# A change to a kernel

A Trainium2 kernel in raw Bass. Each change is traced through the code before it is run; then its result is given, and at the end why.

## The inputs

From the reference program:

~~~python
D_MODEL = 1024
BATCH = 1
SEQ = 512
DEPTH = 2
RW_HEADS = 8
RW_HEAD_DIM = 64
RW_WIDTH = RW_HEADS * RW_HEAD_DIM
RW_DECAY_RANK = 64
RW_ICLR_RANK = 64
RW_GATE_RANK = 128
RW_COLS = 3 * RW_WIDTH + RW_DECAY_RANK + RW_ICLR_RANK + RW_GATE_RANK
RW_GN_EPS = 64e-5
RET_HEADS = 4
RET_QK_DIM = 64
RET_V_DIM = 128
RET_QK_WIDTH = RET_HEADS * RET_QK_DIM
RET_V_WIDTH = RET_HEADS * RET_V_DIM
RET_COLS = 2 * RET_QK_WIDTH + 2 * RET_V_WIDTH
RET_CHUNK = 128
ROPE_BASE = 10000.0
SG_GROUPS = 4
SG_CHUNK = 128
SG_WIDTH = 512
SG_GROUP_DIM = SG_WIDTH // SG_GROUPS
SG_COLS = 2 * SG_WIDTH
N_BRANCH = 3
BRANCH_WIDTH = 512
GATE_COLS = N_BRANCH * D_MODEL
IN_COLS = RW_COLS + RET_COLS + SG_COLS + GATE_COLS
D_FF = 2816
CONV_WIDTH = 3
EPS = 1e-6
N_HEADS = 4
HEAD_DIM = 64
BR_WIDTH = N_HEADS * HEAD_DIM
N_BRANCH_2 = 5
N_MEM = 256
ROPE_THETA = 10000.0
Q_BLOCK = 128
DSA_TOPK_MAX = 256
IDX_HEADS = 4
IDX_DIM = 32
KV_LATENT = 128
NSA_KV_DIM = 64
CMP_LEN = 32
CMP_STRIDE = 16
def setup_inputs(seed=0):
    out = dict(first_inputs(seed))
    for name, value in second_inputs(seed + 1).items():
        if name != "x":
            out[name + "_2"] = value
    return out
def setup_inputs(seed=0):
    import zlib
    import numpy as np
    out = dict(_drawn_inputs(seed))
    spreads = {}
    factors = {'rw_w_up': 8.0,
     'rw_a0': 4.8,
     'rw_k_k': 4.971,
     'rw_k_a': 4.233,
     'rw_lnx_g': 4.426,
     'rw_lnx_b': 8.0,
     'sg_ln_g': 5.07,
     'sg_ln_b': 8.0,
     'ffn_conv_b': 3.88,
     'norm_g_2': 3.821,
     'kv_norm_2': 8.0,
     'nsa_pe_k_2': 8.0,
     'nsa_pe_v_2': 3.962,
     'nsa_wc1_k_2': 2.726,
     'nsa_wc2_k_2': 2.73,
     'mem_norm_2': 8.0,
     'final_norm_2': 2.788}
    for name, (base, spread) in spreads.items():
        noise = np.random.default_rng([zlib.crc32(name.encode()), seed]).standard_normal(out[name].shape)
        drawn = base * np.exp(spread * noise) if base else spread * noise
        out[name] = jnp.asarray(drawn.astype(out[name].dtype))
    for name, factor in factors.items():
        out[name] = (out[name] * factor).astype(out[name].dtype)
    return out
~~~

## The kernel

This version passes the check below. Parts that the changes do not touch are left out, as marked.

~~~python
from contextlib import ExitStack, contextmanager
import numpy as np
import concourse.bass as bass
import concourse.mybir as mybir
F32 = mybir.dt.float32
F32R = mybir.dt.float32r
I32 = mybir.dt.int32
ALU = mybir.AluOpType
ACT = mybir.ActivationFunctionType
AX = mybir.AxisListType
P = 128
T = 512
D = 1024
KD = D // P
DEPTH = 2
CH = 128
# ... lines 17 to 25 left out
DECAY_RATE = float(np.exp(-0.5))
# ... lines 27 to 61 left out
def constants1b():
# ... lines 63 to 75 left out
    pos = np.arange(T) % CH
# ... lines 77 to 83 left out
    half = width // 2
# ... lines 85 to 99 left out
    def settle(self):
        self.engine.wait_ge(self.sem, self.n)
# ... lines 102 to 112 left out
    sems = {name: stack.enter_context(nc.semaphore(f"{name}_{side}")) for name in names if not (landed and name in LANDED)}
# ... lines 114 to 128 left out
def stream(sp, sems, core, unit, count, blocks=KD, ring=RING, freed="split", ahead=False):
# ... lines 130 to 154 left out
def three_passes(pe, bank, core, half, h_ready=None):
# ... lines 156 to 158 left out
        mm = block_passes(pe, bank, core, half, k, core.hh[:, k, :], core.hl[:, k, :], k == 0, k == KD - 1)
# ... lines 160 to 164 left out
def project(pe, sems, core, count, h_ready=None):
# ... lines 166 to 169 left out
        three_passes(pe, core.banks[s][:, :], core, s % 2, h_ready).then_inc(sems["projected"], 1)
# ... lines 171 to 184 left out
def sum_tile(dve, sems, core, d):
# ... lines 186 to 189 left out
    dve.tensor_tensor(total, total, core.squares[:, d % 2, :], ALU.add).then_inc(sems["summed"], 1)
# ... lines 191 to 208 left out
def spread_root(pe, sems, core, first=0, bank=7):
    for c in range(NCH):
        mm = pe.matmul(core.banks[bank][:, c * CH:(c + 1) * CH], core.by_token[:, first + c:first + c + 1].to_broadcast([P, P]),
                       core.eye[:, :], start=True, stop=True)
    mm.then_inc(sems["spread"], 1)
OPENING = ["spread", "root_ready", "u_rounded", "u_split"]
def opening_round(act, sems, core, gain, high):
    for k in range(KD):
# ... lines 217 to 220 left out
        if k == 3:
            act.wait_ge(sems["spread"], 1)
            act.copy(core.root[:, :], core.banks[7][:, :]).then_inc(sems["root_ready"], 1)
# ... lines 224 to 236 left out
def norm_scale(dve, sems, own, x, root, gain, out, tiles=KD):
# ... lines 238 to 244 left out
def norm_raw(dve, sems, core, gain, tmp, k):
# ... lines 246 to 249 left out
def norm_high(act, sems, core, tmp, k):
    act.wait_ge(sems["raw"], k + 1)
    act.copy(core.hh[:, k, :], tmp[:, k % 4, :]).then_inc(sems["h_rounded"], 1)
def norm_low(dve, sems, core, tmp, k):
# ... lines 254 to 260 left out
A_TILE = RW_TILES
# ... lines 262 to 280 left out
def rwkv(nc, core, layer, b, units, loads, y, landed):
    par, small, con, banks = core.par, core.small, core.con, core.banks
    x_flat = core.x[:, :, :].rearrange("p a t -> p (a t)")
    p, rate, gate, bonus, tok, staging = b["p_rw"], b["C"], b["D"], b["F"], b["tok"], b["staging"]
    decay, lw = b["B"], p[:, A_TILE:A_TILE + 4, :]
    b_flat = decay[:, :, :].rearrange("p a t -> p (a t)")
    r, k, v = (p[:, 4 * n:4 * n + 4, :] for n in range(3))
    kk, grow, tmp = core.x[:, 0:4, :], core.x[:, 4:8, :], y
# ... lines 289 to 333 left out
    with phase(nc, *LANDED, "projected", "evacuated", "scaled", "mixed", "rounded", "split", *NORM, *OPENING, "params", "x_spilled",
# ... lines 335 to 337 left out
               "own", "own_act", landed=landed) as (block, sems):
# ... lines 339 to 360 left out
        def _(pe):
            def tile_block(s, kb):
# ... lines 363 to 374 left out
                if kb == KD - 1:
                    mm.then_inc(sems["projected"], 1)
# ... lines 377 to 384 left out
            def product(j, lhsT, rhs):
# ... lines 386 to 389 left out
                pe.matmul(banks[2 + j % 6][:, :], lhsT, rhs, start=True, stop=True).then_inc(sems["prep_mm"], 1)
            def lora_product(j):
                lo, m = 64 * (j % 2), j // 2
                product(j, lora[lo:lo + 64, m * P:(m + 1) * P], p[lo:lo + 64, 12, :])
            spread_root(pe, sems, core)
            for s in range(RW_TILES):
                for kb in range(KD):
                    tile_block(s, kb)
                if s == 3:
                    pe.wait_ge(sems["params"], 16 * len(loads))
                    pe.wait_ge(sems["hidden"], 2)
# ... lines 401 to 536 left out
            for g in range(GROUPS):
# ... lines 538 to 546 left out
                turn(g, 1, 0, rate).then_inc(sems["tok_mm"], 1)
# ... lines 548 to 583 left out
        def _(act):
# ... lines 585 to 587 left out
            def step(s):
                act.wait_ge(sems["projected"], s + 1)
# ... lines 590 to 597 left out
                else:
                    if s >= RW_TILES + 2:
                        act.wait_ge(sems[f"spilled{s % 2}"], 16 * ((s - RW_TILES) // 2))
                    act.copy(staging[:, s % 2, :], banks[s % 2][:, :]).then_inc(sems["evacuated"], 1)
            def product(j):
                m = j // 2 if j < 8 else j % 4
                act.wait_ge(sems["prep_mm"], j + 1)
                bank = banks[2 + j % 6][:, :]
                if j < 8 and j % 2 == 0:
                    done = act.activation(lw[:, m, :], bank, ACT.Sigmoid, bias=col("w0", m))
                elif j < 8:
                    done = act.activation(rate[:, m, :], bank, ACT.Sigmoid, bias=col("a0", m))
                else:
                    done = act.copy(gate[:, m, :], bank)
                done.then_inc(sems["prep_out"], 1)
            for s in range(RW_TILES):
# ... lines 614 to 617 left out
                if s == 1:
                    act.wait_ge(sems["mixed"], 1)
                    act.activation(p[0:64, 12, :], p[0:64, 12, :], ACT.Tanh).then_inc(sems["hidden"], 1)
                    act.wait_ge(sems["mixed"], 2)
                    act.activation(p[:, 13, :], p[:, 13, :], ACT.Sigmoid).then_inc(sems["hidden"], 1)
# ... lines 623 to 628 left out
                if s == 6:
                    act.wait_ge(sems["prep_out"], 8)
                    for m in range(4):
                        act.activation(tmp[:, m, :], rate[:, m, :], ACT.Identity, bias=one_less_ka[:, m:m + 1], scale=col("k_a", m))\
                            .then_inc(sems["key_factor"], 1)
                    act.wait_ge(sems["x_spilled"], 16)
                    act.wait_ge(sems["mixed"], 6)
                    for m in range(4):
                        act.activation(grow[:, m, :], k[:, m, :], ACT.Square, scale=col("k_k", m)).then_inc(sems["keys_squared"], 1)
# ... lines 638 to 654 stand in the diff
                    step(at[0])
                    at[0] += 1
            for n in range(3):
                steps(("tail", n))
            def recur(piece):
                if piece is None:
                    return
# ... lines 662 to 665 left out
                if what == "u":
                    act.wait_ge(sems["u_mm"], c + 1)
                    act.copy(u_out.rearrange("p (k i) n -> p k i n", k=2), in_pairs(both_banks(3, 256, P), 64)).then_inc(sems["u_out"], 1)
            for g in range(GROUPS):
                if g >= 2:
                    act.wait_ge(sems["ys_mm"], 2 * g - 2)
                for i in range(3):
                    turned = both_banks((2, 2, 1)[i], (0, 256, 0)[i], 256)
                    act.wait_ge(sems["tok_mm"], 2 * g + (1, 1, 2)[i])
                    act.copy(tok[:, g % 2, i, :].rearrange("p (k f) -> p k f", k=2), turned).then_inc(sems["tok_out"], 1)
# ... lines 676 to 679 left out
                for h in range(2):
                    act.copy(inv_t[g % 2][half(h), 4:8, :], neg_nt(g % 2)[half(1 - h), 4:8, :]).then_inc(sems["crossed"], 1)
                steps(("pair", g))
                for l in range(1, LEVELS + 1):
                    act.wait_ge(sems["x_mm"], LEVELS * g + l)
                    act.copy(xs.rearrange("p (k i) n -> p k i n", k=2), in_pairs(both_banks(2, 0, 256), 64)).then_inc(sems["x_out"], 1)
# ... lines 686 to 703 left out
        def _(dve):
            own = Own(dve, sems["own"])
# ... lines 706 to 714 left out
            for s in range(RW_TILES):
                bank = banks[s % 2][:, :]
                if s < RW_UNSCALED:
                    dve.wait_ge(sems["projected"], s + 1)
# ... lines 719 to 725 left out
                dve.scalar_tensor_tensor(out=p[:, tile, 1:], in0=banks[s % 2][:, 0:T - 1], scalar=col("mu", tile), in1=p[:, tile, 1:],
                                         op0=ALU.mult, op1=ALU.add).then_inc(sems["mixed"], 1)
# ... lines 728 to 730 left out
                if s == 5:
                    dve.wait_ge(sems["params"], 16 * len(loads))
                    dve.wait_ge(sems["prep_out"], 7)
                    for m in range(4):
                        own(dve.tensor_tensor_scan(decay[:, m, :], table("scan", T), lw[:, m, :], 0.0, ALU.mult, ALU.add))
                if s == 6:
# ... lines 737 to 744 left out
                    own(dve.tensor_tensor(by_chunk(factor)[:, :, 0:NRC - 1], by_chunk(end)[:, :, 0:NRC - 1], by_chunk(mid)[:, :, 1:NRC],
                                          ALU.add))
                    for m in range(4):
                        own(dve.tensor_tensor(chunks[m], chunks[m], mid[:, NRC * m:NRC * (m + 1)].rearrange("p (c o) -> p c o", o=1)
                                              .to_broadcast([P, NRC, RCH]), ALU.subtract))
                if s == 7:
                    own.settle()
                    own(dve.tensor_tensor(lw, decay[:, :, :], lw, ALU.subtract))
                    own.tell(sems["exponents"])
                if s == 9:
# ... lines 755 to 773 stand in the diff
                    low(at[0] + 2)
                    at[0] += 1
            own(dve.tensor_tensor(rate[:, :, :], rate[:, :, :], kk, ALU.mult))
            lows(("tail", 0))
            for m in range(4):
                dve.wait_ge(sems["prep_mm"], 17 + m)
# ... lines 780 to 792 stand in the diff
            dve.sem_inc(sems["s_ready"], 1)
            dve.sem_inc(sems["ready"], 1)
            lows(("tail", 2))
            def second_kind(bank):
                return bank[:, P:2 * P].rearrange("p (i n) -> p i n", i=2)
            def recur(piece):
                if piece is None or piece[0] == "u":
                    return
# ... lines 801 to 808 left out
                if c < NRC - 1:
                    by_kind = state.rearrange("p (k i) n -> p k i n", k=2)
                    own(dve.tensor_tensor(by_kind, by_kind, in_pairs(both_banks(3, 256, P), 64), ALU.add))
                    own.settle()
                    dve.tensor_tensor(state, state, by_chunk(factor)[:, :, c:c + 1].to_broadcast([P, 4, 64]), ALU.mult)\
# ... lines 814 to 817 left out
                dve.tensor_tensor(y[:, 2:4, t], y[:, 2:4, t], second_kind(banks[7]), ALU.add).then_inc(sems["y_out"], 1)
            for g in range(GROUPS):
# ... lines 820 to 833 left out
                dve.tensor_tensor(inv, inv, small_mask("ident64"), ALU.add).then_inc(sems["init"], 1)
# ... lines 835 to 838 left out
                dve.tensor_tensor(inv_t[s], inv_t[s], small_mask("ident64"), ALU.add).then_inc(sems["init"], 1)
# ... lines 840 to 844 left out
                for l in range(1, LEVELS + 1):
# ... lines 846 to 848 left out
                    if l < LEVELS:
# ... lines 850 to 853 left out
                        dve.tensor_tensor(by_kind, by_kind, in_pairs(both_banks(2, 256, 256), 64), ALU.add).then_inc(sems["inv_out"], 1)
# ... lines 855 to 857 left out
                    dve.tensor_tensor(inv_t[s], inv_t[s], eight(banks[2][:, :]), ALU.add).then_inc(sems["invT_out"], 1)
# ... lines 859 to 878 left out
        self.unit, self.first, self.count, self.banks, self.staging = unit, first, count, banks, staging
# ... lines 880 to 890 left out
def extra_transfers(sp, sems, core, e, begun=False):
# ... lines 892 to 903 left out
    for half in range(2):
        sp.wait_ge(sems[SPILLED[half]], 16 * ((e.count + 1 - half) // 2))
def extra_products(pe, sems, core, e, name):
    for n in range(e.pe_at, min(e.pe_at + e.blocks[name], KD * e.count)):
# ... lines 908 to 912 left out
        mm = block_passes(pe, e.bank(t)[:, :], core, t % 2, k, core.hh[:, k, :], core.hl[:, k, :], k == 0, k == KD - 1)
        if k == KD - 1:
            mm.then_inc(sems["projected"], 1)
    e.pe_at += e.blocks[name]
def extra_high(act, sems, core, e, t):
    if t < e.count:
        act.wait_ge(sems[LANDED[t % RING]], 16 * (1 + t // RING))
        if t >= 2:
            act.wait_ge(sems["projected"], t - 1)
        high_part(act, sems, core, (t % RING, KD * P), t % 2)
def extra_evacuations(act, sems, core, e, name):
    while e.act_at < e.done.get(name, 0):
        t = e.act_at
        act.wait_ge(sems["projected"], t + 1)
        if t >= 2:
            act.wait_ge(sems[SPILLED[t % 2]], 16 * (t // 2))
        act.copy(e.staging[t % 2], e.bank(t)[:, :]).then_inc(sems["evacuated"], 1)
# ... lines 930 to 942 left out
def branches(nc, core, b, y_rw, y, y_sg, e, first_gates):
    con, banks, ident, par, small = core.con_b, core.banks, core.ident, core.par, core.small_b
    p_rs, tmp, root, ws = b["p_rs"], b["tmp"], b["root"], b["ws"]
# ... lines 946 to 954 left out
    with phase(nc, *EXTRA, "tables", "qk_landed", "v_landed", "sv_landed", "su_landed", "g_landed", "small_landed", "mean_mm",
# ... lines 956 to 975 left out
        def _(pe):
# ... lines 977 to 1030 left out
            for c in range(NCH):
# ... lines 1032 to 1034 left out
                if c < NCH - 1:
                    for h in range(4):
                        m, lo = h // 2, 64 * (h % 2)
# ... lines 1038 to 1042 left out
                for half in range(2):
                    for m in range(2):
                        h, lo = 2 * m + half, 64 * half
# ... lines 1046 to 1059 left out
            for h in range(4):
                pe.wait_ge(sems["squared"], h + 1)
                pe.matmul(banks[sum_banks[h]][:, :], core.ones[:, :], tmp[:, h, :], start=True, stop=True).then_inc(sems["summed"], 1)
# ... lines 1063 to 1086 left out
        def _(act):
# ... lines 1088 to 1095 left out
            for m in range(4):
                act.wait_ge(sems["var_mm"], m + 1)
                act.activation(root[:, m, :], banks[m][:, :], ACT.Ln, bias=core.eps[:, 1:2], scale=1.0 / 64).then_inc(sems["rw_read"], 1)
            act.wait_ge(sems["rw_read"], 4)
            for m in range(4):
                act.activation(root[:, m, :], root[:, m, :], ACT.Exp, scale=-0.5).then_inc(sems["rw_rooted"], 1)
            taken("variances")
            for c in range(NCH):
                act.wait_ge(sems["v_mm"], c + 1)
                act.copy(b["vt"][:, c, :], banks[(5, 7)[c % 2]][:, :]).then_inc(sems["v_out"], 1)
# ... lines 1106 to 1113 left out
            for c in range(NCH):
                for half in range(2):
                    act.wait_ge(sems["y_mm"], 2 * c + half + 1)
                    act.copy(y[:, half::2, c * CH:(c + 1) * CH], wide(banks[(1, 7)[half]][:, 0:256], 2)).then_inc(sems["y_out"], 1)
                taken(("y", c))
            act.wait_ge(sems["g_landed"], 16)
            act.activation(g, g, ACT.Silu).then_inc(sems["gated"], 1)
# ... lines 1121 to 1127 left out
            act.activation(core.root[:, :], core.root[:, :], ACT.Exp, scale=-0.5).then_inc(sems["sg_rooted"], 1)
            act.wait_ge(sems["sum_read"], 4)
            act.activation(root[:, :, :], root[:, :, :], ACT.Exp, scale=-0.5).then_inc(sems["rooted"], 1)
            taken("sums")
            for c in range(NCH):
                act.wait_ge(sems["sg_t_mm"], c + 1)
                act.copy(b["vt"][:, c, :], banks[(1, 7)[c % 2]][:, :]).then_inc(sems["sg_t_out"], 1)
            taken("turned")
        @block.vector
        def _(dve):
            own = Own(dve, sems["own"])
            scale = 64 ** -0.5
# ... lines 1140 to 1151 left out
            for m in range(4):
# ... lines 1153 to 1156 left out
                dve.tensor_tensor(root[:, m, :], tmp[:, m, :], tmp[:, m, :], ALU.mult).then_inc(sems["centred"], 1)
# ... lines 1158 to 1162 left out
            for m in range(4):
# ... lines 1164 to 1171 left out
                dve.tensor_tensor(y_rw[:, m, :], tmp[:, m, :], b["D"][:, m, :], ALU.mult).then_inc(sems["rw_done"], 1)
# ... lines 1173 to 1212 left out
            for h in range(4):
                dve.tensor_tensor(tmp[:, h, :], y[:, h, :], y[:, h, :], ALU.mult).then_inc(sems["squared"], 1)
# ... lines 1215 to 1219 left out
            for m in range(4):
                dve.tensor_scalar(sg_v[:, m, :], sg_v[:, m, :], par_at("ln_b", m), None, ALU.add).then_inc(sems["sg_normed"], 1)
# ... lines 1222 to 1232 left out
def merge(nc, core, layer, gates, branch, out_units, ys, highs, lows, blocks, merged, gate, part, following, stored, reload, loads=()):
    n_br = len(ys)
    kept = stored.shape[2]
    own = n_br - kept
    per = own + 1
    count = KD * per
    banks, x = core.banks, core.x
# ... lines 1240 to 1243 left out
    with nc.sbuf_tensor(f"squares{core.count}", [P, 3, T], F32) as core.squares, \
# ... lines 1245 to 1349 left out
                act.wait_ge(sems["projected"], d + 1)
# ... lines 1351 to 1355 left out
        def _(dve):
# ... lines 1357 to 1371 left out
            for n in range(count):
# ... lines 1373 to 1382 left out
                for s in range(n_br):
# ... lines 1384 to 1390 left out
                    if s:
# ... lines 1392 to 1394 left out
                        dve.tensor_tensor(merged[:, d, :], merged[:, d, :], part[:, s % 2, :], ALU.add).then_inc(sems["added"], 1)
# ... lines 1396 to 1398 left out
            for d in range(KD):
                dve.wait_ge(sems["projected"], d + 1)
                dve.tensor_tensor(x[:, d, :], x[:, d, :], banks[d % 3][:, :], ALU.add).then_inc(sems["x_added"], 1)
# ... lines 1402 to 1407 left out
def ffn(nc, core, up_units, down_units, conv, high, low, landed, following, loads, rope=None, final=None):
    par, banks, x = core.par, core.banks, core.x
# ... lines 1410 to 1413 left out
    with nc.sbuf_tensor(f"squares{core.count}", [P, 3, T], F32) as core.squares, \
# ... lines 1415 to 1425 left out
        def _(sp):
            stream(sp, sems, core, up_units, count, ahead=True)
            for n in range(count, total):
# ... lines 1429 to 1431 left out
                if rope is not None and n == count + RING - 1:
                    sp.wait_ge(sems["projected"], count)
# ... lines 1434 to 1466 left out
        def _(act):
            opening_round(act, sems, core, gain, core.hh)
            def high_weights(n):
                if n < total:
                    act.wait_ge(sems[LANDED[n % RING]], 16 * (1 + n // RING))
                    act.copy(core.wh[:, n % 2, 0:width(n)], place(n)).then_inc(sems["rounded"], 1)
            def silu(j):
                act.wait_ge(sems["evacuated"], 2 * j + 1)
                act.activation(conv[:, 2 * j % 4, :], conv[:, 2 * j % 4, :], ACT.Silu).then_inc(sems["silu"], 1)
# ... lines 1476 to 1478 left out
            for n in range(count):
                j = n // 2
                act.wait_ge(sems["projected"], n + 1)
# ... lines 1482 to 1508 left out
        def _(dve):
            own = Own(dve, sems["own"])
# ... lines 1511 to 1523 left out
            for n in range(count):
                bank, c = banks[n % 4], conv[:, n % 4, :]
                dve.wait_ge(sems["projected"], n + 1)
# ... lines 1527 to 1532 left out
                dve.scalar_tensor_tensor(out=c[:, 2:], in0=bank[:, 0:T - 2], scalar=tap(0, n), in1=c[:, 2:],
                                         op0=ALU.mult, op1=ALU.add).then_inc(sems["evacuated"], 1)
# ... lines 1535 to 1540 left out
            for m, (d, half) in enumerate(DOWN_ORDER):
                dve.wait_ge(sems["down_mm"], m + 1)
                if half:
                    dve.tensor_tensor(x[:, d, :], x[:, d, :], down_bank(d), ALU.add).then_inc(sems["added"], 1)
# ... lines 1545 to 1577 left out
def split_weights(nc, core, blocks=KD):
    core.count = core.count + 1
    with nc.sbuf_tensor(f"weights_high{core.count}", [P, 2, blocks * P], F32R) as core.wh, \
            nc.sbuf_tensor(f"weights_low{core.count}", [P, 2, blocks * P], F32R) as core.wl:
        yield
def block1_layer(nc, core, layer, w, positions):
    with ExitStack() as outer:
        def buf(stack, name, shape, dt=F32):
            return stack.enter_context(nc.sbuf_tensor(f"{name}{layer}", [P] + shape, dt))
        core.hh, core.hl = buf(outer, "h_high1", [KD, T], F32R), buf(outer, "h_low1", [KD, T], F32R)
# ... lines 1588 to 1590 left out
        core.con = buf(outer, "con1_sb", [NCONST1])
# ... lines 1592 to 1627 left out
        with split_weights(nc, core, 12), nc.sbuf_tensor(f"y_high1{layer}", [P, 12, T], F32R) as y_high, \
                nc.sbuf_tensor(f"y_low1{layer}", [P, 12, T], F32R) as y_low, nc.sbuf_tensor(f"gate1{layer}", [P, 4, T], F32) as gate, \
                nc.sbuf_tensor(f"stored1{layer}", [P, 2, 1, T], F32) as stored:
# ... lines 1631 to 1634 left out
    with nc.sbuf_tensor(f"h_high2{layer}", [P, KD, T], F32R) as core.hh, nc.sbuf_tensor(f"h_low2{layer}", [P, KD, T], F32R) as core.hl, \
            nc.sbuf_tensor(f"ffn_high{layer}", [P, FFN_TILES, T], F32R) as f_high, nc.sbuf_tensor(f"ffn_low{layer}", [P, FFN_TILES, T], F32R) as f_low, \
            nc.sbuf_tensor(f"conv{layer}", [P, 4, T], F32) as conv, split_weights(nc, core, DOWN):
# ... lines 1638 to 1695 left out
N_MEM = 256
CMP_LEN, CMP_STRIDE = 32, 16
N_CMP = (T - CMP_LEN) // CMP_STRIDE + 1
# ... lines 1699 to 1726 left out
class RopeTables:
    def __init__(self, nc, w, positions, at):
        def placed(name, shape, dt, tile):
# ... lines 1730 to 1757 left out
        own(dve.scalar_tensor_tensor(out=a, in0=t, scalar=-(high, middle, low)[m - 6], in1=a, op0=ALU.mult, op1=ALU.add))
# ... lines 1759 to 1788 left out
def final_sum(dve, sems, f, d):
# ... lines 1790 to 1793 left out
    dve.tensor_tensor(total, total, f.squares[:, d % 2, :], ALU.add).then_inc(sems["summed_f"], 1)
# ... lines 1795 to 1802 left out
def final_root(act, sems, core):
    act.wait_ge(sems["scaled_f"], 1)
    act.activation(core.by_token[:, 2 * NCH:3 * NCH], core.by_token[:, 2 * NCH:3 * NCH], ACT.Sqrt, bias=core.eps[:, 0:1], scale=1.0 / D)\
# ... lines 1806 to 1822 left out
def project2(nc, core, units, b, p, gain, tmp, u_high, u_low, loads, landed, last_gain=None):
    con, small, par, banks, tables = b["con"], core.small, core.par, core.banks, b["tables"]
# ... lines 1825 to 1832 left out
    turning += [(ka[:, m, :], 32, 0, P) for m in range(2)]
    swaps = [rows // half for _, half, _, rows in turning]
    f, fa, lf = b["tm_s"][:, :, FOX_F:FOX_F + 4], b["f_abs"], b["f_log"]
    x_flat = core.x[:, :, :].rearrange("p a t -> p (a t)")
    mem = x_flat[:, 0:KD * N_MEM].rearrange("p (k n) -> p k n", k=KD)
    wm, w1 = x_flat[:, KD * N_MEM:2 * KD * N_MEM], x_flat
    half_w = KD * N_MEM
    turn, mem_tmp = tmp[:, 0:2, :], tmp[:, 2:4, :].rearrange("p a (c n) -> p (a c) n", c=2)
# ... lines 1841 to 1852 stand in the diff
            if n < UNSCALED:
                engine.wait_ge(sems["scaled"], n + 1)
            else:
                engine.wait_ge(sems["evacuated"], n - UNSCALED + 1)
        @block.sync
        def _(sp):
            def spill():
# ... lines 1860 to 1877 left out
            for n in range(RING, count):
# ... lines 1879 to 1902 left out
                if n == 27:
                    sp.wait_ge(sems["mk_mm"], 1)
                    sp.dma_start(wm, b["wm_dram"][:, half_w:2 * half_w]).then_inc(sems["wv_landed"], 16)
                if n == 30:
                    sp.wait_ge(sems["mv_mm"], 1)
                    sp.dma_start(w1, b["w1_dram"]).then_inc(sems["w1_landed"], 16)
# ... lines 1909 to 1912 left out
        def _(pe):
# ... lines 1914 to 1916 left out
                                   mem[:, k, :], start=(k == 0), stop=(k == KD - 1))
                return mm
            def values(name, done):
                for i in range(4):
                    for m in range(2):
                        mm = pe.transpose(banks[6 + i // 2][:, (i % 2) * 256 + m * P:(i % 2) * 256 + (m + 1) * P],
                                          p[:, tl[name] + m, i * P:(i + 1) * P], core.eye[:, :])
# ... lines 1924 to 1932 stand in the diff
                if n == 2:
                    await_tile(pe, "idx_k")
                    for i in range(4):
                        mm = pe.transpose(banks[4][:, i * P:(i + 1) * P], tile("idx_k")[:, i * P:(i + 1) * P], core.eye[:, :])
                    mm.then_inc(sems["sc_mm"], 1)
                if n == 5:
                    pe.wait_ge(sems["params"], 16 * len(loads))
                if n == 8:
# ... lines 1941 to 1943 left out
                    pe.matmul(banks[6][:, :], core.ones[:, :], tmp[:, 2, :], start=True, stop=True).then_inc(sems["ckv_sum"], 1)
# ... lines 1945 to 1964 left out
                if n == 19:
                    pe.wait_ge(sems["sc_out"], 1)
                    await_tile(pe, "vs_vw")
                    for i in range(4):
                        mm = pe.transpose(banks[4][:, i * P:(i + 1) * P], tile("vs_vw")[:, i * P:(i + 1) * P], core.eye[:, :])
# ... lines 1970 to 1978 left out
                if n == 21:
                    pe.wait_ge(sems["mem_inverted"], 1)
                    pe.wait_ge(sems["vs_out"], 1)
                    for c in range(2):
                        mm = pe.matmul(banks[4][:, c * P:(c + 1) * P], mem_root[:, c:c + 1].to_broadcast([P, P]), core.eye[:, :],
                                       start=True, stop=True)
                    mm.then_inc(sems["mem_spread"], 1)
                if n == 23:
                    pe.wait_ge(sems["mem_normed"], KD)
                    pe.wait_ge(sems["wk_landed"], 16)
                    memory_keys(0)
                    memory_keys(1).then_inc(sems["mk_mm"], 1)
                if n == 26:
# ... lines 1992 to 1998 left out
                    mm.then_inc(sems["mv_mm"], 1)
                if n == 30:
                    pe.wait_ge(sems["placed"], 1)
                    pe.wait_ge(sems["w1_landed"], 16)
                if n in (30, 31):
                    for j in range(CMP_LEN // 2 * (n - 30), CMP_LEN // 2 * (n - 29)):
                        compressed(j)
                if n == 32:
# ... lines 2007 to 2014 stand in the diff
                    pe.matmul(banks[7][:, 0:N_CMP], small[:, SMALL2["w2_k"]:SMALL2["w2_k"] + P], hidden[:, 0, 0:N_CMP],
                              start=True, stop=True)
                    pe.matmul(banks[7][0:N_CMP, 64:128], hidden[:, 1, 0:N_CMP], small[:, SMALL2["w2_v"]:SMALL2["w2_v"] + 64],
                              start=True, stop=True).then_inc(sems["cmp_mm"], 1)
            spread_root(pe, sems, core)
            if last_gain is not None:
                spread_root(pe, sems, core, NCH, 6)
            for n in range(count):
# ... lines 2023 to 2034 left out
                mm.then_inc(sems["projected"], 1)
                beside(n)
        @block.scalar
        def _(act):
            own = Own(act, sems["own_act"])
            def beside(n):
                if n == 3:
                    act.wait_ge(sems["sc_mm"], 1)
                    act.copy(b["tm_s"][:, :, :], wide(banks[4][:, :], 4)[:, :, 32:32 + N_SCALARS]).then_inc(sems["sc_out"], 1)
                if n == 7:
                    await_tile(act, "ckv")
                    act.wait_ge(sems["normed"], KD)
                    act.activation(tmp[:, 2, :], ckv, ACT.Square).then_inc(sems["ckv_squared"], 1)
# ... lines 2048 to 2062 left out
                if n == 13:
                    for m in range(2):
                        act.wait_ge(sems["ka_mm"], m + 1)
                        act.copy(ka[:, m, :], banks[6 + m][:, :]).then_inc(sems["ka_out"], 1)
                if n == 15:
                    act.wait_ge(sems["va_mm"], 1)
                    for i in range(2):
                        own(act.copy(b["dsa_v"][:, 2 * i:2 * i + 2, :], wide(banks[6 + i][:, :], 2)))
                    own.tell(sems["va_out"])
                for at, mm, turned, done in ((17, "fv_mm", "tm_fv", "fv_out"), (19, "sv_mm", "tm_sv", "sv_out")):
                    if n == at:
                        act.wait_ge(sems[mm], 1)
                        for i in range(2):
                            own(act.copy(b[turned][:, 2 * i:2 * i + 2, :], wide(banks[6 + i][:, :], 2)))
# ... lines 2077 to 2084 left out
                if n == 20:
                    act.wait_ge(sems["vs_mm"], 1)
                    act.copy(tile("vs_vw"), banks[4][:, :]).then_inc(sems["vs_out"], 1)
                    act.wait_ge(sems["mem_sum"], KD)
                    for c in range(2):
                        act.activation(mem_root[:, c:c + 1], banks[6 + c][:, 0:1], ACT.Sqrt, bias=core.eps[:, 0:1], scale=1.0 / D)\
                            .then_inc(sems["mem_rooted"], 1)
                if n == 24:
                    act.wait_ge(sems["mk_mm"], 1)
                    act.copy(b["mem_k"][:, :, :], wide(banks[5][:, :], 2)).then_inc(sems["mk_out"], 1)
                if 25 <= n < 30:
                    z = p[:, tl[("dsa_z", "fox_z", "sb_z", "nsa_z", "mem_z")[n - 25]]:tl[("dsa_z", "fox_z", "sb_z", "nsa_z", "mem_z")[n - 25]] + 2, :]
                    if n == 25:
                        own.settle()
                        act.wait_ge(sems["evacuated"], at_order["mem_z1"] - UNSCALED + 1)
                    own(act.activation(z, z, ACT.Silu))
# ... lines 2101 to 2123 stand in the diff
                if n >= UNSCALED:
                    act.copy(out(n), banks[n % RING][:, :]).then_inc(sems["evacuated"], 1)
# ... lines 2126 to 2133 stand in the diff
            def beside(n):
                if n == 4:
                    dve.wait_ge(sems["sc_out"], 1)
                    fb = par[:, PAR2["fox_b"]:PAR2["fox_b"] + 4].rearrange("p (o h) -> p o h", o=1).to_broadcast([P, 4, 4])
                    own(dve.tensor_tensor(lf[:, :, :], f, fb, ALU.add))
                    own.tell(sems["f_biased"])
                if n in TURN_AT:
# ... lines 2141 to 2149 left out
                    own(dve.tensor_tensor(x[0:rows, :], x[0:rows, :], t[0:rows, :], ALU.add))
# ... lines 2151 to 2165 left out
                if n == 22:
                    dve.wait_ge(sems["mem_spread"], 1)
                    for k in range(KD):
                        at = PAR2["mem_norm"] + k
                        dve.scalar_tensor_tensor(out=mem[:, k, :], in0=mem[:, k, :], scalar=par[:, at:at + 1],
                                                 in1=banks[4][:, 0:N_MEM], op0=ALU.mult, op1=ALU.mult).then_inc(sems["mem_normed"], 1)
                if n == 26:
# ... lines 2173 to 2185 stand in the diff
                if n < UNSCALED:
                    dve.wait_ge(sems["projected"], n + 1)
                    dve.tensor_tensor(out(n), banks[n % RING][:, :], core.root[:, :], ALU.mult).then_inc(sems["scaled"], 1)
                if n + 2 < count:
                    dve.wait_ge(sems["rounded"], n + 3)
                    low_part(dve, sems, core, ((n + 2) % RING, KD * P), n % 2)
                if n < 4:
                    norm_raw(dve, sems, core, gain, tmp, 2 * n)
                    norm_raw(dve, sems, core, gain, tmp, 2 * n + 1)
                    norm_low(dve, sems, core, tmp, 2 * n)
                    norm_low(dve, sems, core, tmp, 2 * n + 1)
# ... lines 2197 to 2202 left out
                beside(n)
def attention(nc, core, b, pairs, forgotten, e, first_gates):
    banks, ident = core.banks, core.ident2
# ... lines 2206 to 2222 left out
    with phase(nc, *EXTRA, "cum_mm", "cum_out", "logit_mm", "masked", "exped", "inverted", "ready", "scaled", "t_mm", "t_out", "pv_mm",
# ... lines 2224 to 2285 left out
        def _(act):
# ... lines 2287 to 2294 left out
            def evacuate(s):
# ... lines 2296 to 2301 left out
                for h in range(2):
                    act.wait_ge(sems["t_mm"], 2 * s + h + 1)
                    act.copy(turned[0:rows, s % 2, h, 0:w], banks[4 + h][0:rows, 0:w]).then_inc(sems["t_out"], 1)
            def scale(s):
# ... lines 2306 to 2324 left out
            own = Own(dve, sems["own"])
# ... lines 2326 to 2350 left out
                    own(dve.tensor_tensor(sums, sums, pair(s)["row"](steps[s][1]), ALU.mult))
# ... lines 2352 to 2384 left out
def stick_breaking(nc, core, b, p, e):
    con, banks = b["con"], core.banks
# ... lines 2387 to 2402 left out
    with phase(nc, *EXTRA, "rel_mm", "rel_out", "weighted", "z_mm", "z_out", "logged", "soft", "cum_mm", "less", "weights", "pv_mm", "y_out", "own", "own_act") as (block, sems):
# ... lines 2404 to 2407 left out
        def _(pe):
# ... lines 2409 to 2416 left out
            def logits(h):
                m, lo = h // 2, 64 * (h % 2)
# ... lines 2419 to 2428 left out
            for h in range(4):
                m, lo = h // 2, 64 * (h % 2)
# ... lines 2431 to 2454 left out
        def _(act):
# ... lines 2456 to 2479 left out
            for h in range(4):
# ... lines 2481 to 2486 left out
                act.activation(whole(zs, h), whole(zs, h), ACT.Exp).then_inc(sems["weights"], 1)
            extra_evacuations(act, sems, core, e, 3)
        @block.vector
        def _(dve):
            own = Own(dve, sems["own"])
# ... lines 2492 to 2523 left out
            for h in range(4):
# ... lines 2525 to 2536 left out
                m, lo = h // 2, 64 * (h % 2)
# ... lines 2538 to 2550 left out
def block2_layer(nc, core, layer, w, con, tables):
    with ExitStack() as outer:
# ... lines 2553 to 2556 left out
        core.hh, core.hl = buf(outer, "h_high3", [KD, T], F32R), buf(outer, "h_low3", [KD, T], F32R)
# ... lines 2558 to 2570 left out
        with split_weights(nc, core), nc.sbuf_tensor(f"norm_tmp3{layer}", [P, 4, T], F32) as tmp:
# ... lines 2572 to 2583 left out
        with ExitStack() as stack:
            b["cum"], b["stats"] = buf(stack, "cum", [2, T]), buf(stack, "stats", [3, 6])
            with ExitStack() as scratch:
# ... lines 2587 to 2594 left out
                with nc.sbuf_tensor(f"rel{layer}", [P, 4, T], F32) as b["rel"], nc.sbuf_tensor(f"stick_low{layer}", [P, 2, KD * P], F32R) as core.wl:
# ... lines 2596 to 2606 left out
                def grow(i):
# ... lines 2608 to 2614 left out
                for m in range(2):
# ... lines 2616 to 2620 left out
                    pairs.append(pair("nsa", m, p[:, tl["ks"], :], lambda h, j: b["tm_kv"][:, j, 0:64], lambda h, i: causal(i),
                                      row=gate(1), first=False, last=False))
                    pairs.append(pair("nsa", m, p[:, tl["kw"], :], lambda h, j: b["tm_kv"][:, j, 64:128], lambda h, i: causal(i),
                                      row=gate(2), first=False))
# ... lines 2625 to 2645 left out
        with split_weights(nc, core, 2 * N_BR2), nc.sbuf_tensor(f"y_high2{layer}", [P, 10, T], F32R) as y_high, \
                nc.sbuf_tensor(f"y_low2{layer}", [P, 10, T], F32R) as y_low, nc.sbuf_tensor(f"part2{layer}", [P, 2, T], F32) as part, \
                nc.sbuf_tensor(f"stored2{layer}", [P, 2, N_STORED, T], F32) as stored:
# ... lines 2649 to 2651 left out
def layout2(i):
# ... lines 2653 to 2681 left out
    w1 = [i[n].reshape(DEPTH, CMP_LEN, 64, P).transpose(0, 2, 1, 3) for n in ("nsa_wc1_k_2", "nsa_wc1_v_2")]
# ... lines 2683 to 2685 left out
def program(nc, w, positions, out):
    core = Core()
    ENDED.stack, ENDED.used, ENDED.count = ExitStack(), [], 0
    core.x_spill = nc.dram_tensor("x_spill", (P, KD, T), F32, kind="Internal").ap()
    core.g_spill = nc.dram_tensor("g_spill", (KD * N_STORED, P, T), F32, kind="Internal").ap()
    core.t_spill = nc.dram_tensor("t_spill", (P, 4, T), F32, kind="Internal").ap()
    core.p_spill = nc.dram_tensor("p_spill", (RET_TILES + SG_TILES, P, T), F32, kind="Internal").ap()
    with ExitStack() as stack:
        def buf(ctx, name, shape):
            return ctx.enter_context(nc.sbuf_tensor(name, [P] + shape, F32))
        core.x, core.ring = buf(stack, "x", [KD, T]), buf(stack, "ring", [RING_COLUMNS])
        core.slots = core.ring
        core.count = 0
        core.landed = [[stack.enter_context(nc.semaphore(f"{side}_{name}")) for name in LANDED] for side in ("one", "other", "third")]
        core.root, core.ones, core.eps, core.tiny = (buf(stack, "root", [T]), buf(stack, "ones", [P]), buf(stack, "eps", [2]),
                                                     buf(stack, "tiny", [128]))
        core.bank_pairs = [stack.enter_context(nc.psum_tensor(f"banks{n}", [P, 2 * T], F32)) for n in range(4)]
        core.banks = [core.bank_pairs[n // 2][:, (n % 2) * T:(n % 2 + 1) * T] for n in range(8)]
        core.gains, core.both_gains, core.zeros = buf(stack, "gains", [2 * KD]), buf(stack, "both_gains", [KD]), buf(stack, "zeros", [N_MEM])
        gains = core.gains
        core.par2 = buf(stack, "par2_sb", [NPAR2])
        core.eye, core.by_token = buf(stack, "eye", [P]), buf(stack, "by_token", [3 * NCH + 1])
        with ExitStack() as ctx:
            core.par = buf(ctx, "par1_sb", [NPAR1])
            with nc.sbuf_tensor("squares0", [P, 3, T], F32) as core.squares, \
# ... lines 2711 to 2775 left out
~~~

## The check

Each version is built for the chip and then run in the instruction-level simulator with its race detector on. The run must end, and the outputs must be finite and agree with the reference within bounds. A version can fail by a data race, a semaphore race, a deadlock, NaN or inf, wrong values, a read of memory that it has not written, or a refusal by the build. The simulator fills memory that was never written with NaN and refuses most reads of bytes that still belong to an earlier tile.

## Change 1, to the kernel above

~~~diff
--- before.py
+++ after.py
@@ -638,17 +638,21 @@
                 if s == 7:
                     for m in range(4):
                         act.mul(kk[:, m, :], k[:, m, :], col("k_k", m)).then_inc(sems["scaled_keys"], 1)
+                if s == 9:
+                    act.wait_ge(sems["exponents"], 1)
+                    act.activation(lw, lw, ACT.Exp, scale=-DECAY_RATE).then_inc(sems["before_exp"], 1)
+                    act.activation(core.tiny[:, 96:128], core.tiny[:, 96:128], ACT.Exp, scale=-DECAY_RATE).then_inc(sems["grown"], 1)
                 if s == 10:
+                    act.wait_ge(sems["prep_mm"], 16)
+                    own(act.activation(grow, decay[:, :, :], ACT.Exp, scale=DECAY_RATE))
+                    own.settle()
+                    act.activation(decay[:, :, :], decay[:, :, :], ACT.Exp, scale=-DECAY_RATE).then_inc(sems["grown"], 1)
+                if s == 11:
                     act.wait_ge(sems["keys_out"], 4)
                     own(act.activation(bonus[:, :, :], bonus[:, :, :], ACT.Ln))
                     own.settle()
+                if s == 12:
                     act.activation(bonus[:, :, :], bonus[:, :, :], ACT.Exp, scale=-0.5).then_inc(sems["keys_rooted"], 1)
-                    act.wait_ge(sems["exponents"], 1)
-                    act.activation(lw, lw, ACT.Exp, scale=-DECAY_RATE).then_inc(sems["before_exp"], 1)
-                    act.activation(core.tiny[:, 96:128], core.tiny[:, 96:128], ACT.Exp, scale=-DECAY_RATE).then_inc(sems["grown"], 1)
-                    own(act.activation(grow, decay[:, :, :], ACT.Exp, scale=DECAY_RATE))
-                    own.settle()
-                    act.activation(decay[:, :, :], decay[:, :, :], ACT.Exp, scale=-DECAY_RATE).then_inc(sems["grown"], 1)
             at = [RW_TILES]
             def steps(name):
                 while at[0] < done[name]:
@@ -755,19 +759,26 @@
                     for m in range(4):
                         dve.wait_ge(sems["prep_mm"], 13 + m)
                         dve.tensor_scalar(bonus[:, m, :], banks[2 + m][:, :], 1e-24, None, ALU.max).then_inc(sems["keys_out"], 1)
-                if s == 12:
+                if s == 8:
                     for name in ("key_factor", "keys_squared", "scaled_keys"):
                         dve.wait_ge(sems[name], 4)
+                    own(dve.tensor_tensor(k, k, tmp[:, :, :], ALU.mult))
+                if s == 10:
+                    own.settle()
                     dve.wait_ge(sems["mixed"], 10)
-                    own(dve.tensor_tensor(k, k, tmp[:, :, :], ALU.mult))
-                    own.settle()
                     for m in range(4):
                         own(dve.scalar_tensor_tensor(out=tmp[:, m, :], in0=r[:, m, :], scalar=col("r_k", m), in1=k[:, m, :],
                                                      op0=ALU.mult, op1=ALU.mult))
                     own.tell(sems["rkk"])
-            dve.wait_ge(sems["keys_rooted"], 1)
-            own(dve.tensor_tensor(kk, kk, bonus[:, :, :], ALU.mult))
-            own.settle()
+                if s == 11:
+                    dve.wait_ge(sems["grown"], 2)
+                    own(dve.tensor_tensor(k, k, grow, ALU.mult))
+                if s == 12:
+                    own(dve.tensor_tensor(r, r, decay[:, :, :], ALU.mult))
+                if s == 13:
+                    dve.wait_ge(sems["keys_rooted"], 1)
+                    own(dve.tensor_tensor(kk, kk, bonus[:, :, :], ALU.mult))
+                    own.settle()
             at = [RW_TILES]
             def lows(name):
                 while at[0] < done[name]:
@@ -780,13 +791,10 @@
                 dve.wait_ge(sems["mixed"], RW_TILES)
                 own(dve.tensor_tensor(bonus[:, m, :], banks[2 + (16 + m) % 6][:, :], v[:, m, :], ALU.mult))
             dve.wait_ge(sems["before_exp"], 1)
+            own.settle()
+            own(dve.tensor_tensor(rate[:, :, :], rate[:, :, :], grow, ALU.mult))
             own(dve.tensor_tensor(lw, lw, kk, ALU.mult))
-            own.settle()
-            dve.wait_ge(sems["grown"], 2)
-            own(dve.tensor_tensor(rate[:, :, :], rate[:, :, :], grow, ALU.mult))
             lows(("tail", 1))
-            own(dve.tensor_tensor(k, k, grow, ALU.mult))
-            own(dve.tensor_tensor(r, r, decay[:, :, :], ALU.mult))
             own.settle()
             own(dve.memset(state, 0.0))
             own.settle()
@@ -1841,12 +1849,13 @@
     placed = turn.rearrange("p a t -> p (a t)")
     hidden_t = tmp[:, 2, 0:2 * P].rearrange("p (h n) -> p h n", h=2)
     hidden = tmp[:, 3, 0:64].rearrange("p (h n) -> p h n", h=2)
+    folds, halves = tmp[:, 2, 2 * P:2 * P + 32], tmp[:, 2, 2 * P + 64:3 * P]
     mem_root = core.by_token[:, 2 * NCH:2 * NCH + 2]
     with phase(nc, *LANDED, "projected", "evacuated", "scaled", "rounded", "split", *NORM, *OPENING, "params", "x_normed", "x_spilled",
                "index_copied", "kw_copied", "ks_copied", "mem_landed", "wk_landed", "wv_landed", "w1_landed", "sc_mm", "sc_out",
                "ckv_squared", "ckv_sum", "ckv_rooted", "ckv_normed", "swapped0", "swapped1", "turned", "ka_mm", "ka_out", "va_mm", "va_out", "fv_mm",
                "fv_out", "sv_mm", "sv_out", "vs_mm", "vs_out", "mem_squared", "mem_sum", "mem_rooted", "mem_inverted", "mem_spread",
-               "mem_normed", "mk_mm", "mk_out", "mv_mm", "mv_out", "placed", "hid_mm", "hid_silu", "hid_turned", "hid_out", "cmp_mm",
+               "mem_normed", "mk_mm", "mk_out", "mv_mm", "mv_out", "placed", "hid_mm", "hid_parts", "hid_turned", "hid_out", "cmp_mm",
                "f_biased", "f_exped", "own", "own_act", landed=landed) as (block, sems):
         def await_tile(engine, name):
             n = at_order[name]
@@ -1924,9 +1933,9 @@
                 mm.then_inc(sems[done], 1)
             def compressed(j):
                 for half in range(2):
-                    lo = 64 * half
-                    mm = pe.matmul(banks[(7, 4)[half]][0:N_CMP, 0:P], placed[lo:lo + 64, j * N_CMP:(j + 1) * N_CMP],
-                                   w1[lo:lo + 64, j * P:(j + 1) * P], start=(j == 0), stop=(j == CMP_LEN - 1))
+                    lo, row = 64 * half, 32 * (j % 4)
+                    mm = pe.matmul(banks[(7, 4)[half]][row:row + 32, 0:P], placed[lo:lo + 64, j * 32:(j + 1) * 32],
+                                   w1[lo:lo + 64, j * P:(j + 1) * P], start=(j < 4), stop=(j >= CMP_LEN - 4))
                     if j == CMP_LEN - 1:
                         mm.then_inc(sems["hid_mm"], 1)
             def beside(n):
@@ -2007,8 +2016,8 @@
                     pe.wait_ge(sems["mk_out"], 1)
                     pe.wait_ge(sems["mv_out"], 1)
                     for half in range(2):
-                        pe.wait_ge(sems["hid_silu"], half + 1)
-                        pe.transpose(banks[5 + half][:, 0:N_CMP], hidden_t[0:N_CMP, half, :], core.eye[0:N_CMP, 0:N_CMP])\
+                        pe.wait_ge(sems["hid_parts"], half + 1)
+                        pe.matmul(banks[5 + half][:, 0:32], hidden_t[:, half, :], folds, start=True, stop=True)\
                             .then_inc(sems["hid_turned"], 1)
                 if n == count - 1:
                     pe.wait_ge(sems["hid_out"], 2)
@@ -2101,23 +2110,23 @@
                 if n == 27:
                     act.wait_ge(sems["mv_mm"], 1)
                     act.copy(b["mem_v"][:, :, :], wide(banks[6][:, :], 2)).then_inc(sems["mv_out"], 1)
-                if n == 32:
-                    for half in range(2):
-                        act.wait_ge(sems["hid_mm"], half + 1)
-                        act.activation(hidden_t[0:N_CMP, half, :], banks[(7, 4)[half]][0:N_CMP, 0:P], ACT.Silu)\
-                            .then_inc(sems["hid_silu"], 1)
                 if n == count - 1:
                     act.wait_ge(sems["cmp_mm"], 1)
                     own(act.copy(b["cmp_k"][:, :], banks[7][:, 0:N_CMP]))
                     own(act.copy(b["cmp_v"][:, :], banks[7][0:N_CMP, 64:128]))
                     own.settle()
+            def hidden_units(n):
+                for half in range(2):
+                    if n == 32:
+                        act.wait_ge(sems["hid_mm"], half + 1)
+                        act.copy(hidden_t[:, half, :], banks[(7, 4)[half]][:, 0:P]).then_inc(sems["hid_parts"], 1)
+                    if n == 33:
+                        act.wait_ge(sems["hid_turned"], half + 1)
+                        act.activation(hidden[:, half, 0:N_CMP], banks[5 + half][:, 0:N_CMP], ACT.Silu).then_inc(sems["hid_out"], 1)
             opening_round(act, sems, core, gain, u_high)
             for n in range(count):
-                if n != 32:
-                    act.wait_ge(sems["projected"], n + 1)
-                else:
-                    beside(n)
-                    act.wait_ge(sems["projected"], n + 1)
+                hidden_units(n)
+                act.wait_ge(sems["projected"], n + 1)
                 if n + 2 < count:
                     act.wait_ge(sems[LANDED[(n + 2) % RING]], 16 * (1 + (n + 2) // RING))
                     high_part(act, sems, core, ((n + 2) % RING, KD * P), n % 2)
@@ -2126,8 +2135,7 @@
                 if n < 4:
                     norm_high(act, sems, core, tmp, 2 * n)
                     norm_high(act, sems, core, tmp, 2 * n + 1)
-                if n != 32:
-                    beside(n)
+                beside(n)
         @block.vector
         def _(dve):
             own = Own(dve, sems["own"])
@@ -2173,13 +2181,14 @@
                     x = tile("kc_vc")
                     windows = bass.AP(tensor=x.tensor, offset=x.offset, ap=[list(x.ap[0]), [1, CMP_LEN], [CMP_STRIDE, N_CMP]])
                     pos = small[:, SMALL2["pe"]:SMALL2["pe"] + CMP_LEN].rearrange("p (j o) -> p j o", o=1)
-                    own(dve.tensor_tensor(placed[:, 0:CMP_LEN * N_CMP].rearrange("p (j n) -> p j n", j=CMP_LEN), windows,
-                                          pos.to_broadcast([P, CMP_LEN, N_CMP]), ALU.add))
+                    by_place = placed.rearrange("p (j n) -> p j n", j=CMP_LEN)
+                    own(dve.tensor_tensor(by_place[:, :, 0:N_CMP], windows, pos.to_broadcast([P, CMP_LEN, N_CMP]), ALU.add))
+                    own(dve.memset(by_place[:, :, N_CMP:32], 0.0))
+                    own(dve.tensor_tensor(halves, core.eye[:, 0:64], core.eye[:, 64:P], ALU.add))
+                    own.settle()
+                    own(dve.tensor_tensor(folds, halves[:, 0:32], halves[:, 32:64], ALU.add))
                     own.tell(sems["placed"])
                 if n == count - 1:
-                    for half in range(2):
-                        dve.wait_ge(sems["hid_turned"], half + 1)
-                        dve.tensor_copy(hidden[:, half, 0:N_CMP], banks[5 + half][:, 0:N_CMP]).then_inc(sems["hid_out"], 1)
                     own.settle()
             opening_split(dve, sems, core, gain, u_high, u_low)
             for n in range(count):
~~~

### Trace

1. The hunks in order.
- ACT, rwkv: the exponentials of `lw` and `tiny` move from s == 10 to s == 9, those of `grow` and `decay` run at s == 10 behind a new `prep_mm` 16 wait, the Ln of `bonus` moves to s == 11 and its Exp to s == 12.
- DVE, rwkv: `k *= tmp` moves to s == 8, `rkk` to s == 10, `k *= grow` to s == 11, `r *= decay` to s == 12, `kk *= bonus` to s == 13.
- DVE tail: `rate *= grow` now precedes `lw *= kk`; the `grown` wait and the k and r products leave.
- project2 names: `folds` is tmp[:,2,256:288], `halves` is tmp[:,2,320:384]; `hid_silu` becomes `hid_parts`.
- PE `compressed`: four partition rows of 32, `placed` with a pitch of 32, start for j < 4, stop for j >= 28.
- PE n == 32: a matmul by `folds` replaces the transposes.
- ACT: `hidden_units` at 32 and 33; `beside(n)` always comes last.
- DVE n == 26: a pitched `placed`, a memset and the building of `folds`; the copies at count-1 leave.

2. Do the new s values exist? RW_COLS is 1536+64+64+128 = 1792, which is 14 tiles, so s runs 0..13. s == 13 runs.

3. ACT s == 9 waits `exponents` >= 1, which DVE tells at its s == 7 after `lw = decay - lw`. By then DVE has finished with the values that `decay` holds before its exponential, as far as the printed lines show. `lw` is then exponentiated in place, and its next reader, `lw *= kk`, follows `wait_ge(sems["before_exp"], 1)`. That closes `lw`.

4. ACT s == 10 overwrites `grow`, which holds the squared keys. Who may still read them? The PE key products are j = 12..15: DVE's `prep_mm` 13+m wait reads banks 2+m, and 2 + 12 % 6 = 2 agrees. `act.wait_ge(sems["prep_mm"], 16)` covers j = 15. The old route went through `keys_out`, itself behind `prep_mm` 16, so the new wait asks for less. `decay` is then overwritten in place after `own.settle()`, so the read of `decay` into `grow` is complete.

5. `grown` reaches 1 from `tiny` and 2 from `decay`, both on ACT in FIFO order. DVE's wait for 2 at s == 11 therefore covers `grow` (settled) and `decay`. The removed tail wait is replaced by this earlier one on the same engine, so `rate *= grow` stays ordered.

6. Is `k` safe to change at DVE s == 8? Its other readers are ACT's Square and the `kk` multiplication. DVE waits 4 on each of `key_factor`, `keys_squared` and `scaled_keys`, so all ACT reads are over. ACT waited `mixed` 6 before them, so the four k tiles were mixed. At s == 10 the settle closes the read of k after its write; `mixed` 10 is raised by DVE's own s = 9, already issued. Then `tmp` is rewritten after its settled read.

7. `own.tell(sems["rkk"])` comes before `k *= grow`. Is `rkk` finished reading? Its body is left out, but `exponents` and `placed` are told after unsettled operations, so tell must cover completion. `r *= decay` at s == 12 has the same standing, touching a different slice of `p` from k. The bonus products on PE take `tmp`, so early scaling of k and r reaches no raw consumer in the printed lines.

8. At s == 13 `keys_rooted` comes from ACT s == 12, after the Ln settled at s == 11 behind `keys_out` 4 (DVE s == 9). `kk *= bonus` is settled before `rate *= kk`. The later `bonus = bank * v` overwrites after that settle. In the tail, `own.settle()` precedes `rate *= grow`, so the product rate*kk has landed; `lw *= kk` uses other bytes.

9. Can the loops lock? DVE s == 8 needs ACT s == 7; ACT s == 9 needs DVE s == 7; ACT s == 10 needs PE's j = 15, which DVE s == 9 needs as well; DVE s == 11 needs ACT s == 10; ACT s == 11 needs DVE s == 9; DVE s == 13 needs ACT s == 12. The printed waits form no cycle. The loop's other waits are left out; each moved DVE wait looks one ACT iteration back, while weights are split two tiles ahead.

10. `placed` at pitch 32: 32*32 = 1024, exactly tmp[:,0:2,:]. N_CMP is (512-32)/16+1 = 31, so the memset fills column 31 of every j. All 1024 columns are written, and `placed` is told after a settle and a last tell.

11. `folds`: halves[p,n] is 1 where p % 64 == n, and folds[p,n] is 1 where p % 32 == n. A settle stands between them. tmp[:,2] was `mem_tmp`; DVE's own n == 22 waited `mem_spread`, which follows `mem_sum`, so PE's reads are done. DVE inputs start in one quadrant.

12. `compressed`: j = 0 writes rows 0..31 with start, j = 3 rows 96..127 with start, j = 4 rows 0..31 accumulating, j = 31 rows 96..127 with stop. Do the four starts clear each other? The Trainium skill's PSUM page puts the zero region at bank times the 32-partition quadrants written, and says groups in different quadrants of one bank are independent. Each quadrant gets one start and seven additions.

Row tiles: half 0 contracts partitions 0..63 into bank 7, half 1 64..127 into bank 4, so no two row tiles share a bank. Output starts 0/32/64/96 are the positions that the TensorE page names.

13. Earlier users of those banks: bank 4 was read by DVE at n == 22, and PE waited `mem_normed` KD at 23. Bank 7's last printed reader is ACT's `mem_rooted` at n == 20, behind `mem_inverted` at 21. The new rows share those orders.

14. `hid_mm`: matmuls complete in program order, per the TensorE page, so the increment at j = 31 covers the earlier ones, half 0 before half 1. ACT copies all 128 rows, every one written; row 31 of each quadrant is zero. PE waits `hid_parts` half+1, then computes hidden_t.T @ folds: a [128,32] output with the four partial sums added and turned. Silu now follows the sum, which is the right place. Banks 5 and 6 are guarded by `mk_out` and `mv_out`.

15. ACT at 33 reads columns 0..30 into `hidden`, raising `hid_out` to 2; PE waits 2 at count-1. This needs count-1 >= 33. The line that sets `count` is left out; the old code separated n == 32 from count-1, and named tiles (five q pairs, five z pairs, k and v pairs, singles) suggest about 35. ACT at 32 waits PE's beside(31), whose tile was rounded at ACT 29; ACT at 33 waits PE's beside(32), tile 32 rounded at ACT 30. No cycle. The n == count-1 copy comes after `cmp_mm`, as before.

16. Bank 7 is rewritten by the cmp products after `hid_out`, hence after ACT's copy of it. The DVE copies went with their waits; nothing else used them.

17. No fault survives. The riskiest new access is the four open groups per bank, closed by `start=(j < 4)` with `row = 32 * (j % 4)`, one start per quadrant. Next is `grow`, closed by `act.wait_ge(sems["prep_mm"], 16)`. The remaining doubt is builder treatment of column tiles at 96 and the unseen count. The forecast is a pass.

Verdict before the run: it passes the check (chance of passing: 82 in 100).

### Result

The version passed the check. It also gave the right result on a Trainium2 chip.

## Why change 1 passed

A near version failed with a data race:

~~~text
RaceCondition: Single-core race (core 0)
READ(rw_C0) without proper synchronization with prior op WRITE(rw_C0) which is DVE instruction #105, but this READ is only synchronized with DVE instructions through #104.
Prior Instruction I-3745 : DVE TensorTensor wait:S[own_b]>=29 out=[dt.float32@rw_C0_set:[[2048, 128], [1, 2048]]] in=[dt.float32@rw_C0_set:[[2048, 128], [1, 2048]], dt.float32@x_set:[[4096, 128], [1, 2048]]] op=AluOpType.mult  update:S[own_b]++1
Current Instruction I-3762 : DVE TensorTensor out=[dt.float32@rw_C0_set:[[2048, 128], [1, 2048]]] in=[dt.float32@rw_C0_set:[[2048, 128], [1, 2048]], dt.float32@x_set+2048:[[4096, 128], [1, 2048]]] op=AluOpType.mult  update:S[own_b]++1
~~~

From that version to this one:

~~~diff
--- before.py
+++ after.py
@@ -792,6 +792,7 @@
                 own(dve.tensor_tensor(bonus[:, m, :], banks[2 + (16 + m) % 6][:, :], v[:, m, :], ALU.mult))
             dve.wait_ge(sems["before_exp"], 1)
+            own.settle()
+            own(dve.tensor_tensor(rate[:, :, :], rate[:, :, :], grow, ALU.mult))
             own(dve.tensor_tensor(lw, lw, kk, ALU.mult))
-            own(dve.tensor_tensor(rate[:, :, :], rate[:, :, :], grow, ALU.mult))
             lows(("tail", 1))
             own.settle()
~~~

`rate` is multiplied in place twice on DVE: by `kk` after the tile loop, then by `grow` in the tail. This change moves the second product up and deletes the earlier tail settle that stood before it, so that pair could most easily have broken. The line that holds it is the new `own.settle()` after `dve.wait_ge(sems["before_exp"], 1)`: it waits until DVE's counted operations have completed.

The near version lacks that settle. Its message names the pair: I-3745 multiplies `rw_C0` by `x_set` (`kk`, the first half of `core.x`), and I-3762 reads `rw_C0` and multiplies by `x_set+2048` (`grow`). The read is ordered "through #104" while the write is #105. I-3745's own wait, `own_b` 29, orders what precedes it, not its result. `before_exp` comes from ACT and says nothing of DVE's write. In the kernel before the change, `own.settle()` after `lw *= kk` protected the same pair.

The rule is in the message and on the Vector engine page: the DRAIN makes no same-engine read-after-write safe. That page also says one intervening DVE op removed the stale read in its measured cases; the race detector gives the bonus and `lw` products between no such credit. The near version on a chip: not run.

The trace in hindsight. Step 8 decided it: `own.settle()` "precedes `rate *= grow`, so the product rate*kk has landed". Step 17 ranks the four PSUM groups and `grow` as riskiest instead; the near run points to the settle.

Step 9 is false in "each moved DVE wait looks one ACT iteration back": at s == 8, `key_factor` and `keys_squared` come from ACT's s == 6, two back, and `mixed` 10 is raised by DVE itself. No cycle follows from either.

Step 7 infers what `tell` covers from left-out code, step 6 the order of the mixed tiles, and step 15 the tile count ("about 35"). The pass settles that this build accepts column tiles at 96 and that the count leaves room; the separate chip result shows right values there.

To carry over. When in-place DVE products are reordered and a settle is deleted, check for each tensor that a settle still stands between its last DVE write and its next DVE read; a wait on another engine's semaphore that says nothing of that DVE write does not replace it.
